# A change to a kernel

A Trainium2 kernel in raw Bass. Each change is traced through the code before it is run; then its result is given, and at the end why.

## The inputs

From the reference program:

~~~python
D_MODEL = 1024
BATCH = 1
SEQ = 256
DEPTH = 1
DEC_BATCH = 8
DEC_SEQ = 4
PAST_LEN = 2048
PAGE_SIZE = 128
H_A = 4
DK_A = 128
DV_A = 128
D_A = H_A * DK_A
DV_TOT_A = H_A * DV_A
HGRN_CHUNK = 64
H_B = 8
HD_B = 64
D_B = H_B * HD_B
LORA_W = 64
LORA_A = 64
LORA_G = 128
RW_START = 2 * D_A + 2 * DV_TOT_A
RW_COLS = 3 * D_B + LORA_W + LORA_A + LORA_G
GATE_START = RW_START + RW_COLS
D_IN = GATE_START + 2 * D_MODEL
N_EXPERTS = 32
TOP_K = 4
D_FF = 1024
SWIGLU_LIMIT = 7.0
SWIGLU_ALPHA = 1.702
MOE_BLOCK = 128
EPS = 1e-6
RWKV_GN_EPS = 64e-5
kernel_name = "hgrn2_rwkv7_gated_moe_decode_step"
_drawn_inputs = setup_inputs
def setup_inputs(seed: int = 0) -> dict:
    key = jax.random.key(seed)
    ks = jax.random.split(key, 32)
    def nrm(k, shape, scale):
        return jax.random.normal(k, shape, jnp.float32) * scale
    return {
        "x_prompt": nrm(ks[0], (BATCH, SEQ, D_MODEL), 1.0),
        "x_sample": nrm(ks[1], (DEC_BATCH, DEC_SEQ, D_MODEL), 1.0),
        "state_hgrn": nrm(ks[2], (DEPTH, DEC_BATCH, H_A, DK_A, DV_A), 0.5),
        "state_rwkv": nrm(ks[3], (DEPTH, DEC_BATCH, H_B, HD_B, HD_B), 0.3),
        "state_shift": nrm(ks[4], (DEPTH, DEC_BATCH, D_MODEL), 1.0),
        "norm1_w": 1.0 + nrm(ks[5], (DEPTH, D_MODEL), 0.02),
        "w_in": nrm(ks[6], (DEPTH, D_MODEL, D_IN), D_MODEL ** -0.5),
        "hgrn_lb_logits": nrm(ks[7], (DEPTH + 1, D_A), 0.5),
        "hgrn_gnorm_w": 1.0 + nrm(ks[8], (DEPTH, DV_A), 0.02),
        "rwkv_mu": jax.random.uniform(ks[9], (DEPTH, RW_COLS), jnp.float32),
        "rwkv_w0": nrm(ks[10], (DEPTH, D_B), 0.5),
        "rwkv_w2": nrm(ks[11], (DEPTH, LORA_W, D_B), 0.5 * LORA_W ** -0.5),
        "rwkv_a0": nrm(ks[12], (DEPTH, D_B), 0.1),
        "rwkv_a2": nrm(ks[13], (DEPTH, LORA_A, D_B), 0.5 * LORA_A ** -0.5),
        "rwkv_g2": nrm(ks[14], (DEPTH, LORA_G, D_B), LORA_G ** -0.5),
        "rwkv_k_k": 0.85 + nrm(ks[15], (DEPTH, D_B), 0.02),
        "rwkv_k_a": 1.0 + nrm(ks[16], (DEPTH, D_B), 0.02),
        "rwkv_r_k": nrm(ks[17], (DEPTH, H_B, HD_B), 0.1),
        "rwkv_ln_w": 1.0 + nrm(ks[18], (DEPTH, D_B), 0.02),
        "rwkv_ln_b": nrm(ks[19], (DEPTH, D_B), 0.02),
        "w_branch_a": nrm(ks[20], (DEPTH, DV_TOT_A, D_MODEL), DV_TOT_A ** -0.5),
        "w_branch_b": nrm(ks[21], (DEPTH, D_B, D_MODEL), D_B ** -0.5),
        "w_out": nrm(ks[22], (DEPTH, D_MODEL, D_MODEL), D_MODEL ** -0.5),
        "norm2_w": 1.0 + nrm(ks[23], (DEPTH, D_MODEL), 0.02),
        "router_w": nrm(ks[24], (DEPTH, D_MODEL, N_EXPERTS), D_MODEL ** -0.5),
        "router_b": nrm(ks[25], (DEPTH, N_EXPERTS), 0.01),
        "expert_w_gu": nrm(ks[26], (DEPTH, N_EXPERTS, D_MODEL, 2 * D_FF), D_MODEL ** -0.5),
        "expert_b_gu": nrm(ks[27], (DEPTH, N_EXPERTS, 2 * D_FF), 0.01),
        "expert_w_down": nrm(ks[28], (DEPTH, N_EXPERTS, D_FF, D_MODEL), D_FF ** -0.5),
        "expert_b_down": nrm(ks[29], (DEPTH, N_EXPERTS, D_MODEL), 0.01),
        "final_norm_w": 1.0 + nrm(ks[30], (D_MODEL,), 0.02),
    }
def setup_inputs(seed=0):
    import zlib
    import numpy as np
    out = dict(_drawn_inputs(seed))
    spreads = {}
    factors = {'rwkv_k_k': 3.53, 'expert_b_gu': 8.0, 'expert_b_down': 8.0, 'final_norm_w': 2.764}
    for name, (base, spread) in spreads.items():
        noise = np.random.default_rng([zlib.crc32(name.encode()), seed]).standard_normal(out[name].shape)
        drawn = base * np.exp(spread * noise) if base else spread * noise
        out[name] = __import__('jax').numpy.asarray(drawn.astype(out[name].dtype))
    for name, factor in factors.items():
        out[name] = (out[name] * factor).astype(out[name].dtype)
    return out
~~~

## The kernel

This version passes the check below. Parts that the changes do not touch are left out, as marked.

~~~python
from contextlib import ExitStack
import concourse.bass as bass
from concourse import mybir
P = 128
F32 = mybir.dt.float32
I32 = mybir.dt.int32
BF16 = mybir.dt.bfloat16
U32 = mybir.dt.uint32
ALU = mybir.AluOpType
ACT = mybir.ActivationFunctionType
AX = mybir.AxisListType
D = 1024
KT = D // P
NP_, NS = 256, 32
NB, TS = 8, 4
NT = NP_ + NS
NX = NT + NB
TILES = [(0, 128), (128, 128), (256, 32)]
HA, DA = 4, 128
# ... lines 20 to 30 left out
SLOTS = 64
# ... lines 32 to 36 left out
RING, CH = 12, 2048
RING_MIX = 4
CPC = 256
N_IN = 23
MIX_CHUNKS = N_IN + 4 + 4
GU, DN = 4, 2
ECH = GU + DN
WS = 8
def bcast(ap, shape):
    return ap.to_broadcast(shape)
def layer_kernel(nc, x_prompt, x_sample, state_hgrn, state_rwkv, state_shift, norm1_w, w_in, hgrn_lb_logits,
# ... lines 48 to 52 left out
    with ctx:
# ... lines 54 to 59 left out
        at = [0]
# ... lines 61 to 64 left out
        ident = take(128)
        ones64 = take(128)
        before = take(128)
        ones = take(128)
        rb_bc = take(32)
        off_mix = at[0]
        mask4 = take(512)
        lower = take(128)
# ... lines 73 to 84 left out
        stat = take(64)
# ... lines 86 to 96 left out
        hiT, hgT, vT = (tm[:, i * 1536:(i + 1) * 1536] for i in range(3))
# ... lines 98 to 101 left out
        PL, HR, ZR = scratch[:, 0:5952], scratch[:, 5952:11072], scratch[:, 11072:16384]
# ... lines 103 to 110 left out
        S_s, S0T = PL[:, 0:2048], PL[:, 2048:4096]
        PMs, u0 = PL[:, 4096:5120], PL[:, 5120:5376]
        rhs_s, U_s = PL[:, 5376:5504], PL[:, 5504:5632]
        bg, kg = PL[:, 5632:5760], PL[:, 5760:5888]
# ... lines 115 to 121 stand in the diff
        bnT, knT = fm[9][:, 0:256], fm[9][:, 256:512]
        s_all = arena[:, off3 + 3 * FM:off3 + 3 * FM + 9 * 256]
        gate = [fm[i] for i in (0, 1, 10, 11)]
        qm = fm[3]
        bank = [ctx.enter_context(nc.psum_tensor(f"bank{i}", [P, 512], F32)) for i in range(8)]
# ... lines 127 to 132 left out
        epsc = ltake(2)
        sgT = arena[:, off_lora:off_lora + 3 * 512]
        sq = arena[:, off_lora + 3 * 512:off_lora + 4 * 512]
# ... lines 136 to 177 left out
        def S(name):
            if name not in names:
                names[name] = sem(name)
            return names[name]
        counts = {}
        def done(ins, name):
            ins.then_inc(S(name), 1)
            counts[name] = counts.get(name, 0) + 1
            return counts[name]
        def done_wait(eng, ins, name):
            eng.wait_ge(S(name), done(ins, name))
# ... lines 189 to 196 left out
        def mix_chunk(n):
            s = (n + 3) % RING_MIX if n < N_IN + 6 else n - (N_IN + 6) + RING_MIX
            slot = ring[:, s * CH:(s + 1) * CH]
            if n < N_IN:
                return slot.rearrange("p (k c) -> p k c", k=KT), v_in[:, :, starts[n]:starts[n] + CPC]
            n -= N_IN
            src, k0 = [(ba, 0), (ba, 2), (bb, 0), (bb, 2), (wo, 0), (wo, 2), (wo, 4), (wo, 6)][n]
            return slot.rearrange("p (k c) -> p k c", k=2), src[:, k0:k0 + 2, :]
# ... lines 205 to 208 left out
        def w_load(eng, e, s):
            c = s % ECH
            src = v_gu[bass.ds(e, 1), c] if c < GU else v_dn[bass.ds(e, 1), c - GU]
            eng.dma_start(w_slots[s % WS], src.rearrange("e p c -> (e p) c")).then_inc(w_loaded[s % WS], 16)
# ... lines 213 to 228 left out
        smp_pe = step_counts(s0_T=4, scores=2, stack=2, u0=2, rhs=2, step=6, y=1, state=2, new_T=4)
        smp_act = step_counts(s0=4, stack=2, u0=2, rhs=2, out=4)
        smp_dve = step_counts(ins=1, mask=2, z=6, uexp=2, y=2, new=4)
        smp_pool = step_counts(masks=1, bias=4, vexp=2, decay=1)
# ... lines 233 to 238 stand in the diff
            for t, (o, n) in enumerate(TILES):
                src = x_prompt[0, o:o + n, :] if t < 2 else x_sample.rearrange("b t d -> (b t) d")
                sp.dma_start(xs[0:n, t, :], src).then_inc(S(f"x_loaded{t}"), 16)
            sp.dma_start(xn[NS:NS + NB, 2, :], state_shift[0]).then_inc(S("shift_loaded"), 16)
            for n in list(range(N_IN + 4)) + [N_IN + 6, N_IN + 7, N_IN + 4, N_IN + 5]:
                if n == N_IN + 6:
                    sp.wait_ge(S("oa_done"), 3)
                    for t, (o, rows) in enumerate(TILES):
                        src = x_prompt[0, o:o + rows, :] if t < 2 else x_sample.rearrange("b t d -> (b t) d")
                        sp.dma_start(xr[0:rows, t, :], src).then_inc(S("xr_loaded"), 16)
                    sp.dma_start(norm_bc, norm2_w.partition_broadcast(P)).then_inc(S("norm_loaded"), 16)
                    sp.wait_ge(S("rws_out"), 16 * NB)
                if n >= RING_MIX and n < N_IN + 6:
                    m = n - RING_MIX
                    if m < N_IN:
                        sp.wait_ge(S("pj_done"), pj_after(m))
                    else:
                        sp.wait_ge(S("branch"), 8)
                if n == 1:
                    sp.wait_ge(S("par_loaded"), 16 * 11)
                dst, src = mix_chunk(n)
                sp.dma_start(dst, src).then_inc(ring_loaded[n % RING_MIX] if n < N_IN + 6 else wo_loaded[n - N_IN - 6], 16)
            sp.wait_ge(S("merged"), 8)
            for x in (0, 2, 3):
                sp.dma_start(braw[NE * x:NE * x + NE, :], expert_b_gu[0]).then_inc(S("braw_loaded"), 16)
            sp.dma_start(bdn, expert_b_down[0]).then_inc(S("bdn_loaded"), 16)
            sp.wait_ge(S("rwp_out"), 16)
            for s in (0, 1, 2, 3, 5):
                w_load(sp, 0, s)
            sp.wait_ge(S("wo_done"), 1)
            w_load(sp, 0, 4)
            sp.wait_ge(S("wo_done"), 4)
            for s in (6, 7):
                w_load(sp, 1, s)
            sp.wait_ge(S("xn_done"), 6)
            sp.dma_start(norm_bc, final_norm_w.partition_broadcast(P)).then_inc(S("norm_loaded"), 16)
            for s in range(WS, QUAD * ECH):
                sp.wait_ge(w_used, s - WS + 1)
                w_load(sp, s // ECH, s)
            sp.wait_ge(S("blocks"), 1)
            with sp.Fori(1, sp.value_load(nblk[0:1, 1:2], min_val=NE // QUAD, max_val=BLOCKS // QUAD)) as quad:
                for j in range(QUAD):
                    e = sp.value_load(bt[0:1, bass.ds(quad * QUAD + j, 1)], min_val=0, max_val=NE - 1)
                    for s in range(j * ECH, (j + 1) * ECH):
                        sp.wait_ge(w_used, quad * (QUAD * ECH) + (s - WS + 1))
                        w_load(sp, e, s)
            for t, (o, rows) in enumerate(TILES):
                sp.wait_ge(S("xn_done"), 6 + t + 1)
# ... lines 287 to 293 stand in the diff
        @block.tensor
        def _(pe):
            mm = nc.tensor.matmul
            def chunk_ready(n):
                if n < N_IN + 6:
                    pe.wait_ge(ring_loaded[n % RING_MIX], 16 * (n // RING_MIX + 1))
                else:
                    pe.wait_ge(wo_loaded[n - N_IN - 6], 16)
            pe.wait_ge(S("ident"), 1)
# ... lines 303 to 317 left out
            xv = xnT.rearrange("p (k t) -> p k t", k=KT)
            def project(k, n, j, cols):
                slot, _ = mix_chunk(n)
# ... lines 321 to 324 left out
            def bank_free(k):
                if k >= E_BLOCK:
                    pe.wait_ge(S("pj_evac"), max(E_BLOCK, k - 1))
                elif k >= 4:
                    pe.wait_ge(S("pj_evac"), k - 3)
# ... lines 330 to 356 left out
            for n in range(11, 15):
                chunk_ready(n)
                slot, _ = mix_chunk(n)
# ... lines 360 to 389 left out
            gate_k = [E_BLOCK]
            def gate_tile():
                k = gate_k[0]
                if k >= E_BLOCK + 16:
                    return
                gate_k[0] += 1
                g = k - E_BLOCK
                n = 15 + g // 2
                if g % 2 == 0:
# ... lines 399 to 404 stand in the diff
                q, r = 2 * G + hh // 2, slice(64 * (hh % 2), 64 * (hh % 2) + 64)
                return q, r, slice(NS * hh, NS * hh + NS), q * NT + NP_
            def smp_scores():
                pe.wait_ge(S("smp_dve"), smp_dve["ins"] + 1)
                for G in range(2):
                    pe.wait_ge(S("smp_act"), smp_act["s0"] + G + 1)
                    for hh in range(4):
                        q, r, o, c0 = smp_head(G, hh)
# ... lines 413 to 415 left out
                for G in range(2):
                    pe.wait_ge(S("smp_act"), smp_act["s0"] + G + 3)
                    for hh in range(4):
                        q, r, o, c0 = smp_head(G, hh)
# ... lines 420 to 422 left out
                pe.wait_ge(S("pj_evac"), E_BLOCK)
                for G in range(2):
                    for b in range(NB):
                        for hh in range(4):
                            q, r, o, c0 = smp_head(G, hh)
# ... lines 428 to 431 left out
            def smp_solve():
                for G in range(2):
                    pe.wait_ge(S("smp_dve"), smp_dve["mask"] + G + 1)
# ... lines 435 to 438 left out
                    for hh in range(4):
                        q, r, o, c0 = smp_head(G, hh)
# ... lines 441 to 452 left out
                for G in range(2):
                    pe.wait_ge(S("smp_dve"), smp_dve["z"] + 4 + G + 1)
                    for hh in range(4):
                        q, r, o, c0 = smp_head(G, hh)
# ... lines 457 to 461 left out
            def smp_states():
                for G in range(2):
                    pe.wait_ge(S("smp_pool"), smp_pool["vexp"] + G + 1)
                    for hh in range(4):
                        q, r, o, c0 = smp_head(G, hh)
                        i = mm(bank[4 + q][r, :], stk[o, G * 192 + 128:G * 192 + 192], vexp_s[o, G * 512:(G + 1) * 512], start=True,
                               stop=False, skip_group_check=True)
                for G in range(2):
                    pe.wait_ge(S("smp_dve"), smp_dve["uexp"] + G + 1)
                    for hh in range(4):
                        q, r, o, c0 = smp_head(G, hh)
# ... lines 473 to 487 left out
            def f4(a, h, o, n):
                return a[:, h * NT + o:h * NT + o + n]
# ... lines 490 to 530 left out
            def hgrn_sample():
                pe.wait_ge(S("hg_o_evac"), 1)
# ... lines 533 to 564 left out
            def ob_sums(idx, src):
                n = 4 * NS if idx == 0 else 256
                done(mm(bank[3][:, 0:n], ones64, src[idx], start=True, stop=True), "ob_sums")
            pe.wait_ge(S("hg_o_evac"), 3)
            pe.wait_ge(S("hg_state"), 8)
            pe.wait_ge(S("rw_in"), 1)
            for u in range(4):
# ... lines 572 to 641 stand in the diff
                done(i, "rw_R")
                for hh in range(4):
                    out = bank[2][64 * (hh % 2):64 * (hh % 2) + 64, (hh // 2) * P:(hh // 2 + 1) * P]
                    h = 4 * G + hh
                    mm(out, wta[:, hh * P:hh * P + 64], PM[:, hh * 512 + P:hh * 512 + 256], start=(hh < 2), stop=False,
# ... lines 647 to 655 stand in the diff
                        mm(bank[4 + c][s:s + 64, hp * 64:(hp + 1) * 64], TA, bnT[r, hh * 64:(hh + 1) * 64],
                           start=(hh < 2), stop=True, skip_group_check=True)
                        out = bank[4 + c][s:s + 64, P + hp * 64:P + (hp + 1) * 64]
                        mm(out, knT[r, hh * 64:(hh + 1) * 64], vT[r, t * 512 + h * 64:t * 512 + (h + 1) * 64],
                           start=False, stop=False, skip_group_check=True)
                        i = mm(out, bnT[r, hh * 64:(hh + 1) * 64], W, start=False, stop=False, skip_group_check=True)
                    done(i, "rw_chunk")
                for c in range(4):
                    g = 4 * t + c
                    pe.wait_ge(S("rw_phi"), 4 * u + c + 1)
                    if c:
                        pe.wait_ge(S("rw_state"), 4 * u + c)
# ... lines 668 to 675 left out
                    for hh in range(4):
                        s, hp = 64 * (hh % 2), hh // 2
                        q = 2 * G + hp
                        i = mm(bank[2][s:s + 64, hp * P + C * c:hp * P + C * c + C],
# ... lines 680 to 688 stand in the diff
                i = nc.tensor.transpose(bank[4][0:64, q * P:(q + 1) * P], s_all[:, 8 * 256 + q * 64:8 * 256 + (q + 1) * 64], ident)
            done(i, "rw_end")
            pe.wait_ge(S("ob_rstd"), 4)
            ob_sums(4, y_buf)
            pe.wait_ge(S("oa_done"), 3)
            for t in range(3):
                rows = TILES[t][1]
# ... lines 696 to 699 left out
            pe.wait_ge(S("pj_evac"), E_BLOCK + 16)
            for br in range(2):
# ... lines 702 to 707 left out
                for j in range(KT):
# ... lines 709 to 711 left out
                    for kt in range(4):
                        slot, _ = mix_chunk(N_IN + 2 * br + kt // 2)
# ... lines 714 to 716 left out
                    if n == 2:
                        pe.wait_ge(S("ob_sq"), 5)
# ... lines 719 to 724 left out
            def w_out_tile(t, parts):
                o, rows = TILES[t]
                for kt in range(KT):
                    if t == 2 and kt % 2 == 0:
                        chunk_ready(N_IN + 4 + kt // 2)
                    slot, _ = mix_chunk(N_IN + 4 + kt // 2)
                    if t == 2:
                        pe.wait_ge(S("merged"), kt + 1)
# ... lines 733 to 815 left out
            def pe_pair(quad, p, first=False):
                i = quad * 2 + p
                for x in range(2):
                    s0 = (2 * p + x) * ECH
# ... lines 820 to 879 left out
        def _(act):
            def fn(out, in_, f, **kw):
                return nc.scalar.activation(out, in_, f, **kw)
            nc.scalar.preload_act_table_set("natural_log_exp_and_others")
            r = 0
            for a in (rwkv_mu[0], rwkv_w0[0], rwkv_a0[0], rwkv_k_k[0], rwkv_k_a[0], None, hgrn_lb_logits[0], hgrn_lb_logits[1],
                      rwkv_ln_w[0], rwkv_ln_b[0]):
                src = rwkv_r_k[0].rearrange("(q h) n -> q (h n)", q=4) if a is None else a.rearrange("(r p) -> r p", p=P)
# ... lines 888 to 891 left out
            xv = xnT.rearrange("p (k t) -> p k t", k=KT)
# ... lines 893 to 944 left out
            def evac_ig(k):
                act.wait_ge(S("pj_done"), k + 1)
                if k < 30:
                    dst, m = (hiT, hgT)[(k - 22) // 4], (k - 22) % 4
# ... lines 949 to 965 left out
            done_wait(act, fn(fm[5], fm[5], ACT.Ln), "act_step")
# ... lines 967 to 970 left out
            act.wait_ge(S("pj_evac"), 18)
# ... lines 972 to 974 left out
            act.wait_ge(S("pj_evac"), 22)
# ... lines 976 to 1014 left out
            gate_k = [E_BLOCK]
            def gate_evac():
                k = gate_k[0]
                if k >= E_BLOCK + 16:
                    return
                gate_k[0] += 1
                g = k - E_BLOCK
                act.wait_ge(S("pj_done"), k + 1)
                done(fn(gate[g // 4][:, (g % 4) * NT:(g % 4 + 1) * NT], bank[g % 2][:, 0:NT], ACT.Exp, scale=-1.0), "pj_evac")
            act.wait_ge(S("hg_in"), 1)
            for g in range(3):
                gate_evac()
            for q in range(4):
# ... lines 1028 to 1033 stand in the diff
                done(fn(ktT[0:rows, :], bank[2][0:rows, :], ACT.Copy), "hg_kT_evac")
                if t == 1:
                    act.wait_ge(S("hg_scores"), 3)
                    for g in range(3):
                        gate_evac()
                act.wait_ge(S("hg_o"), n3 + 1)
                if t < 2:
                    i = fn(oH[:, t * 512:(t + 1) * 512], bank[2][:, :], ACT.Copy)
                else:
# ... lines 1043 to 1075 stand in the diff
            def ob_rstd(idx):
                n = 4 * NS if idx == 0 else 256
                act.wait_ge(S("ob_sums"), 2 * idx + 2)
                done_wait(act, fn(sq_buf[idx], bank[3][:, 0:n], ACT.Ln, scale=1.0 / DB, bias=epsc[:, 1:2]), "act_step")
                done(fn(sq_buf[idx], sq_buf[idx], ACT.Exp, scale=-0.5), "ob_rstd")
# ... lines 1081 to 1115 stand in the diff
               .then_inc(S("rwp_out"), 16)
            for t, (o, rows) in enumerate(TILES):
                act.wait_ge(S("gated_T"), t + 1)
                done(fn(oaT.rearrange("p (q t) -> p q t", q=4)[:, :, o:o + rows],
                        bank[5 + t].rearrange("p (q t) -> p q t", q=4)[:, :, 0:rows], ACT.Copy), "gated_T_evac")
            ob_square(4)
            ob_rstd(4)
            def residual_norm(t, wo):
# ... lines 1124 to 1129 left out
                else:
                    for out, c in acc(t):
                        i = fn(res2[r, c], out, ACT.Copy)
                    done_wait(act, i, "act_step")
                    for h in range(2):
                        i = fn(sq2[r, h * 512:(h + 1) * 512], res2[r, h * 512:(h + 1) * 512], ACT.Square, accum_out=st3[r, 4 + h:5 + h])
                done_wait(act, i, "act_step")
                done_wait(act, fn(st3[r, 6 + t:7 + t], st3[r, 2 * t:2 * t + 1], ACT.Identity, bias=st3[r, 2 * t + 1:2 * t + 2]), "act_step")
                done_wait(act, fn(st3[r, 9 + t:10 + t], st3[r, 6 + t:7 + t], ACT.Ln, scale=1.0 / D, bias=epsc[r, 0:1]), "act_step")
# ... lines 1139 to 1159 left out
            fn(xg4, picked4, ACT.Copy).then_inc(S("xg_evac"), 1)
            act.wait_ge(S("wT"), 1)
            fn(wT, bank[0][0:NE, 0:NT], ACT.Copy).then_inc(S("wT_evac"), 1)
            act.wait_ge(S("picked_T"), 1)
            fn(xT, bank[6][:, :], ACT.Copy).then_inc(S("rows_evac"), 1)
            act.wait_ge(S("blocks"), 1)
            nc.scalar.preload_act_table_set("sigmoid_and_others")
            def act_pair(i):
                for x in range(2):
                    if x == 1:
                        act.wait_ge(S("gt_T"), i + 1)
                        act.wait_ge(S("added"), i + 1)
                        fn(GT, bank[6][:, 0:NT], ACT.Copy).then_inc(S("gt_evac"), 1)
                    act.wait_ge(S("glu_ready"), i * 2 + x + 1)
                    fn(sig, glu, ACT.Sigmoid, scale=ALPHA).then_inc(S("sig_ready"), 1)
                    act.wait_ge(S("picked"), i * 2 + x + 2)
                    fn(xg4, picked4, ACT.Copy).then_inc(S("xg_evac"), 1)
                    def rows_T():
                        act.wait_ge(S("picked_T"), i * 2 + x + 2)
                        fn(xT, bank[6][:, :], ACT.Copy).then_inc(S("rows_evac"), 1)
# ... lines 1180 to 1182 left out
                    fn(actT, bank[0][:, :], ACT.Copy).then_inc(S("actT_evac"), 1)
# ... lines 1184 to 1186 left out
                    fn(yo[64 * x:64 * x + 64, 0:512], bank[1][0:64, :], ACT.Copy).then_inc(S("y_evac"), 1)
# ... lines 1188 to 1194 left out
        def _(dve):
            v = nc.vector
            def step(ins, name="dve_step"):
                done_wait(dve, ins, name)
# ... lines 1199 to 1220 left out
            for k in range(14):
# ... lines 1222 to 1225 left out
                dst = quarter(fm[k // 4], k % 4) if k < 12 else (waT, glT)[k - 12]
# ... lines 1227 to 1294 left out
            for s, (n, mid) in enumerate(((C, C // 2 - 1), (TS, TS // 2 - 1))):
                src, dst = chunks(fm[9])[s], chunks(fm[3])[s]
# ... lines 1297 to 1319 left out
            for G in range(2):
                dve.wait_ge(S("smp_pe"), smp_pe["scores"] + G + 1)
# ... lines 1322 to 1347 left out
            def hg_mask(n3, t):
                dve.wait_ge(S("hg_scores"), n3 + 1)
# ... lines 1350 to 1386 left out
                    step(v.tensor_tensor(a, a, bank[6 + g].rearrange("p (b v) -> p b v", b=4), ALU.add), "hg_upd")
            hg_mask(2, 1)
            hg_states(1)
            dve.wait_ge(S("hg_o_evac"), 3)
# ... lines 1391 to 1402 stand in the diff
                                               in1=hgT[0:n, a], op0=ALU.mult, op1=ALU.mult)
                step(i, "oa_done")
            def ob_center(idx):
                n = 4 * NS if idx == 0 else 256
                dve.wait_ge(S("ob_sums"), 2 * idx + 1)
                step(v.scalar_tensor_tensor(out=y_buf[idx], in0=bank[3][:, 0:n], scalar=-1.0 / DB, in1=y_buf[idx], op0=ALU.mult,
                                            op1=ALU.add), "ob_c")
            def ob_final(idx):
                q0, nq, o, n = (0, 4, NP_, NS) if idx == 0 else (2 * ((idx - 1) % 2), 2, P * ((idx - 1) // 2), P)
                y = y_buf[idx]
                cols = [slice((q0 + q) * NT + o, (q0 + q) * NT + o + n) for q in range(nq)]
                dve.wait_ge(S("ob_rstd"), idx + 1)
                step(v.tensor_tensor(y, y, sq_buf[idx], ALU.mult))
                dve.wait_ge(S("smp_pool"), smp_pool["bias"] + 4)
                for q in range(nq):
                    i = v.scalar_tensor_tensor(out=y[:, q * n:(q + 1) * n], in0=y[:, q * n:(q + 1) * n], scalar=pc(par, 42 + q0 + q),
                                               in1=bv[:, cols[q]], op0=ALU.mult, op1=ALU.add)
                step(i)
# ... lines 1421 to 1452 stand in the diff
                                     rt, ALU.add), "rw_R_evac")
                for c in range(4):
                    dve.wait_ge(S("rw_chunk"), 4 * u + c + 1)
# ... lines 1456 to 1461 stand in the diff
                    dve.wait_ge(S("rw_chain"), 4 * u + c + 1)
                    a = (g + 1) * 256 + 2 * G * 64
                    step(v.tensor_tensor(s_all[:, a:a + P].rearrange("p (q v) -> p q v", q=2),
                                         bank[4 + c][:, P:2 * P].rearrange("p (q v) -> p q v", q=2),
                                         bcast(gr[:, 2 * G:2 * G + 2, g:g + 1], [P, 2, 64]), ALU.mult), "rw_state")
                dve.wait_ge(S("rw_y"), u + 1)
                step(v.tensor_copy(y_buf[u + 1], bank[2][:, 0:256]), "rw_y_evac")
            ob_center(4)
            for n in range(16):
                dve.wait_ge(S("branch"), n + 1)
                dve.wait_ge(S("sgate"), n // 4 + 1)
                dst, sg = mT[:, (n % 8) * NT:(n % 8 + 1) * NT], quarter(gate[n // 4], n % 4)
# ... lines 1474 to 1480 left out
            def onehot(out, c0, w, slots, weights=None):
                for t, (o, rows) in enumerate(TILES):
                    dst, src, s1 = out[0:rows, t * w + c0:t * w + c0 + SLOTS], ramp[0:rows, 0:SLOTS], slots[0:rows, t:t + 1]
# ... lines 1484 to 1612 left out
            def step(ins, name="pool_step"):
                done_wait(pool, ins, name)
# ... lines 1615 to 1742 left out
~~~

## The check

Each version is built for the chip and then run in the instruction-level simulator with its race detector on. The run must end, and the outputs must be finite and agree with the reference within bounds. A version can fail by a data race, a semaphore race, a deadlock, NaN or inf, wrong values, a read of memory that it has not written, or a refusal by the build. The simulator fills memory that was never written with NaN and refuses most reads of bytes that still belong to an earlier tile.

## Change 1, to the kernel above

~~~diff
--- before.py
+++ after.py
@@ -115,7 +115,7 @@
         stk, vexp_s, uexp_s = HR[:, 0:384], HR[:, 3584:4608], HR[:, 1536:2560]
         ktT, aT, sH, oH = HR[:, 0:512], HR[:, 512:1024], HR[:, 1024:3584], HR[:, 3584:5120]
         s0h, vexp = ZR[:, 0:4096], ZR[:, 4096:5120]
-        yaT, wta, Qm, Xm = HR[:, 0:512], HR[:, 512:1024], HR[:, 2560:3072], HR[:, 3072:3584]
+        yaT, Qm = HR[:, 0:512], HR[:, 512:1024]
         y_buf = [y_smp] + [HR[:, 1024 + 256 * (u % 2):1280 + 256 * (u % 2)] for u in range(4)]
         sq_buf = [HR[:, 1536:1536 + 4 * NS]] + [HR[:, 1536 + 256 * ((u + 1) % 2):1792 + 256 * ((u + 1) % 2)] for u in range(4)]
         PM, PQ, phi, Rh = ZR[:, 0:2048], ZR[:, 2048:4096], ZR[:, 4096:4608], ZR[:, 4608:4864]
@@ -233,6 +233,12 @@
         def pj_after(n):
             return 2 * (n + 1) if n < 11 else E_BLOCK if n < 15 else E_BLOCK + 2 * (n - 14)
         E_BLOCK = 31
+        WHOLE = 7
+        FILL = (("Y1", 1), ("A0", 2), ("A1", 2), ("A2", 2), ("A3", 2), ("A4", 2), ("Y", 1), ("c0", 1), ("c1", 1), ("c2", 1), ("c3", 3))
+        FILL_U = sum(n for _, n in FILL)
+        def gate_products(u, site):
+            x = [name for name, _ in FILL].index(site)
+            return KT * WHOLE + u * FILL_U + sum(n for _, n in FILL[:x + 1])
         @block.sync
         def _(sp):
             sp.dma_start(norm_bc[0:1, :], norm1_w).then_inc(S("norm_loaded"), 16)
@@ -287,7 +293,8 @@
                 dst = y_prompt[0, o:o + rows, :] if t < 2 else y_sample.rearrange("b t d -> (b t) d")
                 sp.dma_start(dst, xr[0:rows, t, :]).then_inc(S("y_out"), 16)
             sp.wait_ge(S("shift_out"), 32)
-            sp.wait_ge(S("hgrn_out"), 32)
+            sp.wait_ge(S("hgrn_out"), 16)
+            sp.wait_ge(S("hgrnp_out"), 16)
             sp.wait_ge(S("rws_out"), 16 * NB)
             sp.wait_ge(S("rwp_out"), 16)
             sp.wait_ge(S("y_out"), 48)
@@ -399,6 +406,20 @@
                     chunk_ready(n)
                 bank_free(k)
                 project(k, n, g % 2, NT)
+            gate_m = [KT * WHOLE]
+            def fill(u, site):
+                while gate_m[0] < gate_products(u, site):
+                    g, kt = gate_m[0] // KT, gate_m[0] % KT
+                    gate_m[0] += 1
+                    if kt == 0:
+                        if g % 2 == 0:
+                            chunk_ready(15 + g // 2)
+                        bank_free(E_BLOCK + g)
+                    slot, _ = mix_chunk(15 + g // 2)
+                    i = mm(bank[g % 2][:, 0:NT], slot[:, kt, (g % 2) * P:(g % 2 + 1) * P], xv[:, kt, 0:NT],
+                           start=(kt == 0), stop=(kt == KT - 1))
+                    if kt == KT - 1:
+                        done(i, "pj_done")
             vR, At, Rt, Bn, Kn = fm[2], fm[5], fm[6], fm[7], fm[8]
             AR = arena[:, off3 + 5 * FM:off3 + 7 * FM].rearrange("p (a t) -> p a t", a=2)
             def smp_head(G, hh):
@@ -572,70 +593,91 @@
                 t, G = u // 2, u % 2
                 o = 128 * t
                 if u:
-                    pe.wait_ge(S("rw_y_evac"), u)
                     pe.wait_ge(S("ob_rstd"), u)
-                for q in range(2):
-                    for a, src in enumerate((At, Bn, Kn, vR)):
-                        i = nc.tensor.transpose(bank[2 + a // 2][:, (a % 2) * 256 + q * P:(a % 2) * 256 + (q + 1) * P],
-                                                f4(src, 2 * G + q, o, P), ident)
-                done(i, "rw_T")
-                if u:
-                    pe.wait_ge(S("rw_state"), 4 * u)
-                for hh in range(4):
+                def lower_scores(hh):
                     q, r = 2 * G + hh // 2, slice(64 * (hh % 2), 64 * (hh % 2) + 64)
                     c0 = q * NT + o
-                    ar = AR[r, :, c0:c0 + P]
-                    b = bank[4 + hh]
-                    mm(b[:, 0:256], Bn[r, c0:c0 + P], ar, start=True, stop=True)
-                    done(mm(b[:, 256:512], Kn[r, c0:c0 + P], ar, start=True, stop=True), "rw_scores")
-                pe.wait_ge(S("rw_T_evac"), u + 1)
-                for hh in range(4):
+                    return mm(bank[3][:, hh * P:(hh + 1) * P], At[r, c0:c0 + P], Bn[r, c0:c0 + P], start=True, stop=True)
+                def scores(hh, x):
                     q, r = 2 * G + hh // 2, slice(64 * (hh % 2), 64 * (hh % 2) + 64)
                     c0 = q * NT + o
-                    i = mm(bank[2 + hh % 2][:, (hh // 2) * P:(hh // 2 + 1) * P], At[r, c0:c0 + P], Bn[r, c0:c0 + P],
-                           start=True, stop=True)
-                done(i, "rw_L")
-                gate_tile()
-                for lev in range(4):
-                    if lev == 0:
-                        pe.wait_ge(S("rw_masked"), 6 * (u + 1))
-                    else:
-                        pe.wait_ge(S("rw_sq_evac"), 4 * u + lev)
-                    src, dst = (PQ[:, 0:1024], PQ[:, 1024:2048])[::1 if lev % 2 else -1]
+                    if u and x == 0:
+                        pe.wait_ge(S("rw_state"), 4 * (u - 1) + hh + 1)
+                    return mm(bank[4 + hh][:, 256 * x:256 * (x + 1)], (Bn, Kn)[x][r, c0:c0 + P], AR[r, :, c0:c0 + P], start=True, stop=True)
+                lower_scores(0)
+                scores(1, 0)
+                done(lower_scores(2), "rw_L")
+                scores(0, 0)
+                done(scores(1, 1), "rw_scores")
+                done(scores(0, 1), "rw_scores")
+                pe.wait_ge(S("rw_L"), 2 * u + 1)
+                lower_scores(1)
+                done(lower_scores(3), "rw_L")
+                scores(2, 0)
+                scores(3, 0)
+                done(scores(2, 1), "rw_scores")
+                done(scores(3, 1), "rw_scores")
+                if u:
+                    pe.wait_ge(S("rw_y_evac"), u)
+                for x, (s0, s1) in enumerate(((At, Bn), (Kn, vR))):
+                    if x:
+                        pe.wait_ge(S("rw_lower"), u + 1)
+                    for q in range(2):
+                        for y, src in enumerate((s0, s1)):
+                            i = nc.tensor.transpose(bank[2 + x][:, y * 256 + q * P:y * 256 + (q + 1) * P], f4(src, 2 * G + q, o, P), ident)
+                    done(i, "rw_T")
+                def square(lev):
+                    src = PQ[:, 0:1024] if lev % 2 else PQ[:, 1024:2048]
                     for hh in range(4):
                         if lev == 0:
+                            pe.wait_ge(S("rw_masked"), 4 * u + (2, 1, 3, 4)[hh])
                             Pm, Q = PM[:, hh * 512:hh * 512 + P], Qm[:, hh * P:(hh + 1) * P]
                         else:
+                            if hh % 2 == 0:
+                                pe.wait_ge(S("rw_sq_evac"), 8 * u + 2 * (lev - 1) + hh // 2 + 1)
                             Pm, Q = src[:, hh * 256:hh * 256 + P], src[:, hh * 256 + P:(hh + 1) * 256]
                         b, c0 = bank[4 + hh // 2], (hh % 2) * 256
+                        i = mm(b[:, c0:c0 + P], Q, Pm, start=True, stop=True)
                         if lev < 3:
-                            mm(b[:, c0:c0 + P], Q, Pm, start=True, stop=True)
-                        i = mm(b[:, c0 + P:c0 + 256], Pm, Q, start=True, stop=True)
-                    done(i, "rw_sq")
+                            i = mm(b[:, c0 + P:c0 + 256], Pm, Q, start=True, stop=True)
+                        if hh % 2:
+                            done(i, "rw_sq")
+                def apply(lev):
                     if lev == 0:
-                        ob_sums(u, y_buf)
-                    if lev == 2:
-                        pe.wait_ge(S("ob_sq"), u + 1)
-                        ob_sums(u, sq_buf)
-                    if lev < 2:
-                        gate_tile()
-                    pe.wait_ge(S("rw_sq_evac"), 4 * u + lev + 1)
-                    pe.wait_ge(S("rw_X"), 5 * u + lev + 1)
+                        pe.wait_ge(S("rw_Y1_evac"), u + 1)
+                    else:
+                        pe.wait_ge(S("rw_rhs"), 5 * u + lev)
+                        pe.wait_ge(S("rw_sq_evac"), 8 * u + 2 * lev)
+                    src = PQ[:, 0:1024] if lev % 2 else PQ[:, 1024:2048]
                     for hh in range(4):
-                        i = mm(bank[6][:, hh * P:(hh + 1) * P], dst[:, hh * 256 + P:(hh + 1) * 256],
-                               Xm[:, hh * P:(hh + 1) * P], start=True, stop=True)
-                    done(i, "rw_XQ")
+                        Pm = src[:, hh * 256:hh * 256 + P] if lev else PM[:, hh * 512:hh * 512 + P]
+                        i = mm(bank[6][:, hh * P:(hh + 1) * P], Pm, yaT[:, hh * P:(hh + 1) * P], start=True, stop=True)
+                    done(i, "rw_apply")
+                square(0)
+                pe.wait_ge(S("rw_T_evac"), 2 * (u + 1))
                 for hh in range(4):
                     i = mm(bank[7][:, hh * 64:(hh + 1) * 64], PM[:, hh * 512 + 256:hh * 512 + 384],
                            vT[:, t * 512 + (4 * G + hh) * 64:t * 512 + (4 * G + hh + 1) * 64], start=True, stop=True)
                 done(i, "rw_Y1")
-                pe.wait_ge(S("rw_X"), 5 * u + 5)
-                pe.wait_ge(S("rw_Y1_evac"), u + 1)
-                for hh in range(4):
-                    i = mm(bank[6][:, hh * P:(hh + 1) * P], Xm[:, hh * P:(hh + 1) * P], yaT[:, hh * P:(hh + 1) * P],
-                           start=True, stop=True)
-                done(i, "rw_WT")
-                pe.wait_ge(S("rw_WT_evac"), u + 1)
+                ob_sums(u, y_buf)
+                fill(u, "Y1")
+                apply(0)
+                fill(u, "A0")
+                square(1)
+                apply(1)
+                fill(u, "A1")
+                square(2)
+                apply(2)
+                fill(u, "A2")
+                pe.wait_ge(S("ob_sq"), u + 1)
+                ob_sums(u, sq_buf)
+                square(3)
+                apply(3)
+                fill(u, "A3")
+                apply(4)
+                fill(u, "A4")
+                pe.wait_ge(S("rw_rhs"), 5 * (u + 1))
+                wta = yaT
                 for hh in range(4):
                     i = mm(bank[7][64 * (hh % 2):64 * (hh % 2) + 64, (hh // 2) * P:(hh // 2 + 1) * P],
                            wta[:, hh * P + 64:(hh + 1) * P], PM[:, hh * 512 + P:hh * 512 + 256], start=True, stop=True)
@@ -647,9 +689,11 @@
                        skip_group_check=True)
                     mm(out, vT[:, t * 512 + h * 64:t * 512 + (h + 1) * 64], PM[:, hh * 512 + 384:hh * 512 + 512],
                        start=False, stop=False, skip_group_check=True)
-                pe.wait_ge(S("rw_R_evac"), u + 1)
+                fill(u, "Y")
                 for c in range(4):
                     r = slice(C * c, C * c + C)
+                    if c == 3:
+                        pe.wait_ge(S("rw_R_evac"), u + 1)
                     for hh in range(4):
                         h, s, hp = 4 * G + hh, 64 * (hh % 2), hh // 2
                         W, TA = wta[r, hh * P:hh * P + 64], wta[r, hh * P + 64:(hh + 1) * P]
@@ -680,9 +724,9 @@
                                s_all[s:s + 64, g * 256 + q * 64:g * 256 + (q + 1) * 64],
                                Rh[s:s + 64, hp * P + C * c:hp * P + C * c + C], start=False, stop=True,
                                skip_group_check=True)
-                done(i, "rw_y")
-            while gate_k[0] < E_BLOCK + 16:
-                gate_tile()
+                    if c == 3:
+                        done(i, "rw_y")
+                    fill(u, f"c{c}")
             pe.wait_ge(S("rw_state"), 16)
             pe.wait_ge(S("rw_y_evac"), 4)
             for q in range(4):
@@ -1028,6 +1072,13 @@
                 act.wait_ge(S("smp_pe"), smp_pe["new_T"] + q + 1)
                 done(fn(S0T.rearrange("p (b q c) -> p b q c", b=4, q=4)[:, :, q, :], bank[4 + q].rearrange("p (b c) -> p b c", b=4),
                         ACT.Copy), "smp_act")
+            halves = [(slice(0, P), slice(0, 1024)), (slice(0, NS), slice(1024, 1536))]
+            def oa_squares(t):
+                rows = TILES[t][1]
+                for h in range(HA):
+                    c = t * 512 + h * P
+                    i = fn(sq[0:rows, h * P:(h + 1) * P], oH[0:rows, c:c + P], ACT.Square, accum_out=stat[0:rows, 4 * t + h:4 * t + h + 1])
+                done_wait(act, i, "act_step")
             for n3, t in enumerate((0, 2, 1)):
                 act.wait_ge(S("hg_kT"), n3 + 1)
                 rows = TILES[t][1]
@@ -1043,33 +1094,43 @@
                     for h in range(HA):
                         i = fn(oH[0:NS, 1024 + h * P:1024 + (h + 1) * P], bank[4][NS * h:NS * h + NS, 0:P], ACT.Copy)
                 done(i, "hg_o_evac")
+                act.wait_ge(S("hg_o_evac"), n3 + 1)
+                if t == 0:
+                    oa_squares(0)
+                    act.wait_ge(S("pj_evac"), E_BLOCK)
+                    for r, c in halves:
+                        i = fn(sgT[r, c], hgT[r, c], ACT.Exp, scale=-1.0)
+                    done_wait(act, i, "act_step")
                 if t == 2:
                     gate_evac()
+                    oa_squares(2)
+                    for r, c in halves:
+                        i = fn(sgT[r, c], sgT[r, c], ACT.Ln, bias=ones[r, 0:1])
+                    done_wait(act, i, "act_step")
+                    for r, c in halves:
+                        i = fn(sgT[r, c], sgT[r, c], ACT.Exp, scale=-1.0)
+                    done_wait(act, i, "act_step")
                     act.wait_ge(S("hg_upd"), 8)
                     act.dma_start(hgrn_s[0].rearrange("b h k v -> k (b h) v"), s0h.rearrange("p (b h v) -> p (b h) v", b=NB, h=HA))\
                        .then_inc(S("hgrn_out"), 16)
             act.wait_ge(S("hg_state"), 8)
             act.dma_start(hgrn_p[0, 0].rearrange("h k v -> k h v"), sH[:, 3 * 512:4 * 512].rearrange("p (h v) -> p h v", h=HA))\
-               .then_inc(S("hgrn_out"), 16)
+               .then_inc(S("hgrnp_out"), 16)
+            oa_squares(1)
             both = [(slice(0, P), 0, 2), (slice(0, NS), 2, 3)]
-            def oa_factors():
-                act.wait_ge(S("pj_evac"), E_BLOCK)
-                for t, (o, rows) in enumerate(TILES):
-                    for h in range(HA):
-                        c = t * 512 + h * P
-                        i = fn(sq[0:rows, h * P:(h + 1) * P], oH[0:rows, c:c + P], ACT.Square, accum_out=stat[0:rows, 4 * t + h:4 * t + h + 1])
-                    done_wait(act, i, "act_step")
-                for r, t0, t1 in both:
-                    i = fn(sgT[r, t0 * 512:t1 * 512], hgT[r, t0 * 512:t1 * 512], ACT.Exp, scale=-1.0)
-                    i = fn(stat[r, 12 + 4 * t0:12 + 4 * t1], stat[r, 4 * t0:4 * t1], ACT.Ln, scale=1.0 / DA, bias=epsc[r, 0:1])
-                done_wait(act, i, "act_step")
-                for r, t0, t1 in both:
-                    i = fn(sgT[r, t0 * 512:t1 * 512], sgT[r, t0 * 512:t1 * 512], ACT.Ln, bias=ones[r, 0:1])
-                done_wait(act, i, "act_step")
-                for r, t0, t1 in both:
-                    fn(sgT[r, t0 * 512:t1 * 512], sgT[r, t0 * 512:t1 * 512], ACT.Exp, scale=-1.0)
-                    i = fn(stat[r, 24 + 4 * t0:24 + 4 * t1], stat[r, 12 + 4 * t0:12 + 4 * t1], ACT.Exp, scale=-0.5)
-                done(i, "oa_in")
+            for r, t0, t1 in both:
+                i = fn(stat[r, 12 + 4 * t0:12 + 4 * t1], stat[r, 4 * t0:4 * t1], ACT.Ln, scale=1.0 / DA, bias=epsc[r, 0:1])
+            done_wait(act, i, "act_step")
+            for r, t0, t1 in both:
+                i = fn(stat[r, 24 + 4 * t0:24 + 4 * t1], stat[r, 12 + 4 * t0:12 + 4 * t1], ACT.Exp, scale=-0.5)
+            done(i, "oa_in")
+            def gate_evacs(u, site):
+                while gate_k[0] < E_BLOCK + gate_products(u, site) // KT:
+                    gate_evac()
+            def gate_sigmoid(u):
+                act.wait_ge(S("pj_evac"), E_BLOCK + 4 * (u + 1))
+                done_wait(act, fn(gate[u], gate[u], ACT.Ln, bias=ones[:, 0:1]), "act_step")
+                done(fn(gate[u], gate[u], ACT.Exp, scale=-1.0), "sgate")
             def ob_square(idx):
                 act.wait_ge(S("ob_c"), idx + 1)
                 done(fn(sq_buf[idx], y_buf[idx], ACT.Square), "ob_sq")
@@ -1081,35 +1142,38 @@
             ya = yaT.rearrange("p (h c) -> p h c", h=4)
             for u in range(4):
                 t, G = u // 2, u % 2
-                act.wait_ge(S("rw_T"), u + 1)
+                c = t * 512 + 256 * G
+                act.wait_ge(S("rw_T"), 2 * u + 1)
                 fn(ya[:, :, 64:128], bank[2][:, 0:256].rearrange("p (h c) -> p h c", h=4), ACT.Copy)
-                fn(bnT, bank[2][:, 256:512], ACT.Copy)
+                done(fn(bnT, bank[2][:, 256:512], ACT.Copy), "rw_T_evac")
+                act.wait_ge(S("rw_T"), 2 * u + 2)
                 fn(knT, bank[3][:, 0:256], ACT.Copy)
-                c = t * 512 + 256 * G
                 done(fn(vT[:, c:c + 256], bank[3][:, 256:512], ACT.Copy), "rw_T_evac")
-                gate_evac()
-                for lev in range(4):
-                    act.wait_ge(S("rw_sq"), 4 * u + lev + 1)
-                    d0 = 1024 * ((lev + 1) % 2 == 0)
+                def square_evac(lev):
+                    d0 = 1024 if lev % 2 else 0
                     for x in range(2):
+                        act.wait_ge(S("rw_sq"), 8 * u + 2 * lev + x + 1)
                         src, dst = bank[4 + x][:, :], PQ[:, d0 + 512 * x:d0 + 512 * (x + 1)]
                         if lev == 3:
-                            src, dst = (v.rearrange("p (h c) -> p h c", h=2)[:, :, P:2 * P] for v in (src, dst))
-                        i = fn(dst, src, ACT.Copy)
-                    done(i, "rw_sq_evac")
-                    if lev < 2:
-                        gate_evac()
-                    if lev == 1:
-                        ob_square(u)
-                    if lev == 3:
-                        ob_rstd(u)
-                act.wait_ge(S("rw_WT"), u + 1)
-                done(fn(wta, bank[6][:, :], ACT.Copy), "rw_WT_evac")
-                act.wait_ge(S("pj_evac"), E_BLOCK + 4 * (u + 1))
-                done_wait(act, fn(gate[u], gate[u], ACT.Ln, bias=ones[:, 0:1]), "act_step")
-                done(fn(gate[u], gate[u], ACT.Exp, scale=-1.0), "sgate")
-                if u == 0:
-                    oa_factors()
+                            src, dst = (v.rearrange("p (h c) -> p h c", h=2)[:, :, 0:P] for v in (src, dst))
+                        done(fn(dst, src, ACT.Copy), "rw_sq_evac")
+                square_evac(0)
+                gate_evacs(u, "Y1")
+                gate_evacs(u, "A0")
+                square_evac(1)
+                gate_evacs(u, "A1")
+                ob_square(u)
+                square_evac(2)
+                gate_evacs(u, "A2")
+                square_evac(3)
+                ob_rstd(u)
+                gate_evacs(u, "A3")
+                gate_evacs(u, "A4")
+                if u < 3:
+                    gate_sigmoid(u)
+                for site in ("Y", "c0", "c1", "c2", "c3"):
+                    gate_evacs(u, site)
+            gate_sigmoid(3)
             act.wait_ge(S("rw_end"), 1)
             done_wait(act, fn(PM[0:64, 0:512], bank[4][0:64, :], ACT.Copy), "rwp_end")
             act.dma_start(rwkv_p[0, 0].rearrange("h v k -> v h k"), PM[0:64, 0:512].rearrange("p (h k) -> p h k", h=HB))\
@@ -1391,12 +1455,16 @@
             step(v.memset(s_all[:, 0:256], 0.0), "rw_in")
             def heads(a, t, n, h=HB):
                 return a[0:n, t * 512:(t + 1) * 512].rearrange("p (h c) -> p h c", h=h)
-            def gate_a(t):
+            def gate_a_sigmoid(t):
                 n = TILES[t][1]
                 c = slice(t * 512, (t + 1) * 512)
                 dve.wait_ge(S("oa_in"), 1)
                 step(v.tensor_tensor(hgT[0:n, c], hgT[0:n, c], sgT[0:n, c], ALU.mult))
+            def gate_a_norm(t):
+                n = TILES[t][1]
                 step(v.tensor_tensor(heads(hgT, t, n, HA), heads(hgT, t, n, HA), bcast(gn_bc[0:n, :].unsqueeze(1), [n, HA, DA]), ALU.mult))
+            def gate_a(t):
+                n = TILES[t][1]
                 for h in range(HA):
                     a = slice(t * 512 + h * DA, t * 512 + (h + 1) * DA)
                     i = v.scalar_tensor_tensor(out=oH[0:n, a], in0=oH[0:n, a], scalar=stat[0:n, 24 + 4 * t + h:25 + 4 * t + h],
@@ -1421,32 +1489,36 @@
                 dve.wait_ge(S("g_evac"), 4)
                 ob3, g3 = (a.rearrange("p (q t) -> p q t", q=4)[:, q0:q0 + nq, o:o + n] for a in (obT, gF))
                 step(v.tensor_tensor(ob3, y.rearrange("p (q t) -> p q t", q=nq), g3, ALU.mult), "ob_done")
-            Q4 = Qm.rearrange("p (a b c) -> p a b c", a=2, b=2)
             PM4 = PM.rearrange("p (h c) -> p h c", h=4)
-            X4 = Xm.rearrange("p (h c) -> p h c", h=4)
+            def mask(hh):
+                step(v.tensor_tensor(PM4[:, hh, :], bank[4 + hh][:, :], mask4, ALU.mult), "rw_masked")
             for u in range(4):
                 t, G = u // 2, u % 2
                 if u == 0:
-                    dve.wait_ge(S("hgrn_out"), 32)
-                else:
-                    gate_a(u - 1)
-                for hh in range(4):
-                    dve.wait_ge(S("rw_scores"), 4 * u + hh + 1)
-                    step(v.tensor_tensor(PM4[:, hh, :], bank[4 + hh][:, :], mask4, ALU.mult), "rw_masked")
-                dve.wait_ge(S("rw_L"), u + 1)
-                for x in range(2):
-                    step(v.tensor_tensor(Q4[:, :, x, :], bank[2 + x][:, 0:256].rearrange("p (a c) -> p a c", a=2),
-                                         bcast(lower.unsqueeze(1), [P, 2, P]), ALU.mult), "rw_masked")
-                step(v.tensor_tensor(X4, PM4[:, :, 0:P], bcast(ident.unsqueeze(1), [P, 4, P]), ALU.add), "rw_X")
-                for lev in range(4):
-                    dve.wait_ge(S("rw_XQ"), 4 * u + lev + 1)
-                    step(v.tensor_tensor(Xm, Xm, bank[6][:, :], ALU.add), "rw_X")
-                    if lev == 0:
-                        ob_center(u)
+                    dve.wait_ge(S("hgrn_out"), 16)
+                dve.wait_ge(S("rw_scores"), 4 * u + 1)
+                mask(1)
+                dve.wait_ge(S("rw_L"), 2 * u + 2)
+                step(v.tensor_tensor(Qm.rearrange("p (h c) -> p h c", h=4), bank[3].rearrange("p (h c) -> p h c", h=4),
+                                     bcast(lower.unsqueeze(1), [P, 4, P]), ALU.mult), "rw_lower")
+                dve.wait_ge(S("rw_scores"), 4 * u + 2)
+                mask(0)
+                dve.wait_ge(S("rw_scores"), 4 * u + 4)
+                mask(2)
+                mask(3)
                 dve.wait_ge(S("rw_Y1"), u + 1)
                 step(v.tensor_copy(yaT.rearrange("p (h c) -> p h c", h=4)[:, :, 0:64],
                                    bank[7][:, 0:256].rearrange("p (h c) -> p h c", h=4)), "rw_Y1_evac")
-                ob_final(u)
+                ob_center(u)
+                for lev in range(5):
+                    dve.wait_ge(S("rw_apply"), 5 * u + lev + 1)
+                    step(v.tensor_tensor(yaT, yaT, bank[6][:, :], ALU.add), "rw_rhs")
+                    if u < 3 and lev == 0:
+                        gate_a_sigmoid(u)
+                    if u < 3 and lev == 1:
+                        gate_a_norm(u)
+                if u < 3:
+                    gate_a(u)
                 dve.wait_ge(S("rw_R"), u + 1)
                 rt = fm[6].rearrange("p (q t) -> p q t", q=4)[:, 2 * G:2 * G + 2, 128 * t:128 * t + 128]
                 step(v.tensor_tensor(Rh.rearrange("p (q t) -> p q t", q=2), bank[7][:, 0:256].rearrange("p (q t) -> p q t", q=2),
@@ -1456,6 +1528,7 @@
                     step(v.tensor_tensor(phi[:, c * P:(c + 1) * P].rearrange("p (q c) -> p q c", q=2),
                                          bank[4 + c][:, 0:P].rearrange("p (q c) -> p q c", q=2),
                                          bcast(eye64.unsqueeze(1), [P, 2, 64]), ALU.add), "rw_phi")
+                ob_final(u)
                 gr = gamR.rearrange("p (q c) -> p q c", q=4)
                 for c in range(4):
                     g = 4 * t + c
~~~

### Trace

**Step 1, hunks in order.**
- Aliases: `yaT`=HR[0:512], `Qm`=HR[512:1024]; `wta`, `Xm` and the old `Qm` at HR[2560:3072] go.
- `FILL`, `WHOLE`, `gate_products`: constants for gate products.
- SP tail: `hgrn_out` 32 becomes `hgrn_out` 16 plus `hgrnp_out` 16.
- PE `fill`: gate matmuls in parts, banks 0/1, `pj_done`.
- PE loop over u: lower products in bank 3, scores in banks 4-7, transposes in banks 2/3, squares in 4/5, applies in 6, Y1 in 7; new `rw_lower`, `rw_apply`, `rw_rhs`; `rw_L`, `rw_T`, `rw_sq` get finer counts.
- PE chunk loop: `rw_R_evac` wait moves to c==3; `rw_y` moves inside; fills added.
- ACT: oa factors (`sq`, `sgT`, `stat`) spread over the HGRN loop; the `hgrn_p` DMA increments `hgrnp_out`.
- ACT loop: half evacuations, `gate_evacs`, `gate_sigmoid`.
- DVE: `gate_a` in three pieces; mask order 1,0,2,3; in-place `yaT` adds; `ob_final` later; wait `hgrn_out` 16.

**Step 2, fill counts.** The FILL sum is 1+2·5+1+1+1+1+3 = 18. 56+4·18 = 128 = 16 tiles of 8. ACT evacuates 3+3+1 = 7 tiles before the loop, matching `WHOLE`; the PE's early calls are left out. The first fill is g=7, odd, whose chunk 18 was readied by g=6. `bank_free(E_BLOCK+g)` waits for `pj_evac` ≥ k-1, so tile g-2 has been read. `gate_sigmoid(u)` at A4: u=0 has 56+11=67, 8 tiles, needs 4; u=2 has 56+36+11=103, 12 tiles, needs 12; u=3 runs after all 16. Could ACT block before an evacuation that the PE needs? Each `square_evac(lev)` ahead of a site reads a square that the PE issues before that site's fill, and `ob_rstd` reads sums issued before A3. No cycle appears.

**Step 3, bank 3 and row tiles.** `lower_scores(0)` and (2) use rows 0:64, (1) and (3) rows 64:128, all into bank 3. The Trainium skill, in its PSUM page, says different row tiles must not write one bank together. `pe.wait_ge(S("rw_L"), 2 * u + 1)` stands between the pairs. Scores of each head keep one row tile per bank. Transposes into bank 3 wait for `rw_lower` u+1, `ob_sums` for `rw_T_evac` 2(u+1), and the next u's lower products for `ob_rstd` u. The second `ob_sums` follows `ob_sq`, itself after `ob_c`. Each reader is ordered.

**Step 4, banks 4-7 and masks.** At u=1, scores(hh,0) waits for `rw_state` hh+1, the last read of bank 4+hh. DVE masks 1,0,2,3 give `rw_masked` 1,2,3,4; `(2, 1, 3, 4)[hh]` agrees. Head 0's wait at 2 also covers Qm, because DVE's waited `rw_lower` step lies between masks 1 and 0. Bank 5 is written at hh=2, after mask 1. `apply(0)` in bank 6 follows mask 2, and Y1 in bank 7 follows mask 3. Chunk c=3 reuses bank 7 after `rw_R_evac`; c=0,1 follow the level-3 evacuations that `apply(4)` waited for (8u+8); c=2 follows `rw_rhs` 5(u+1).

**Step 5, algebra and PQ halves.** Is the solve the same? Pm holds M transposed and Q holds M. Qᵀ·Pm is the transpose of M², and Pmᵀ·Q is M². Apply adds Pmᵀ·yaT, for M, M², M⁴, M⁸, M¹⁶: with 32-row chunks the five commuting factors complete the inverse. Level 0 evacuates to PQ[0:1024], level 1 to [1024:2048], level 2 to [0:1024], level 3 to [1024:2048]. `square(1)` and `apply(1)` read the low half before `square(2)` is issued; the PE completes matmuls in order, so level 2's overwrite is safe. Level 3 fills only the P half, the half that `apply(4)` reads. Values agree.

**Step 6, yaT and Qm over ktT and aT.** HGRN's matmul reads of those bytes precede `rw_T` and `rw_L` on the PE, and the new writers wait for those. W and TA keep columns 0:64 and 64:128. In place, each add waits for `rw_apply`, and each next apply for `rw_rhs`.

**Step 7, DVE and ACT order.** `ob_final(u)` runs between `rw_phi` and `rw_state`; the PE issues all four chunks before it needs `rw_state`, and ACT's `ob_rstd(u)` precedes. y_buf and sq_buf alternate; `ob_center(u)` comes after `ob_final(u-2)`. oa squares read oH after `hg_o_evac` n3+1; `stat` and `sgT` steps are waited before `oa_in`. sgT is now written earlier, over `off_lora`; the lora reads there are in left-out lines. All three `gate_a` trips run, so `oa_done` reaches 3.

**Step 8, the hgrn_p DMA.** It reads `sH[:, 3 * 512:4 * 512]`, HR[2560:3072]. The before-version made DVE wait for `hgrn_out` 32 at u=0, so everything behind DVE's chain was behind this read. Now DVE waits only for the s0h store, enough for PM and PQ. The new name `hgrnp_out` is waited for once, in SP's tail, and no unchanged line can name it. Who writes HR[2560:3072] meanwhile? Qm left it; y_buf and sq_buf end at 2048. But scratch is 16384 columns, exactly WS·CH. `mix_chunk` places chunks 29 and 30 in ring slots 4 and 5, after `rws_out`, the store from PL; `w_load` of slots 0,1,2,3,5 waits for `rwp_out`, whose source is PM in ZR. These waits fit scratch being the ring's last eight slots. HR[2560:3072] is scratch 8512:9024, in its fifth 2048-column slot, which an expert load would then overwrite. The lines that define `w_slots` and `scratch` are left out, so this is an inference from waits and sizes.

**Step 9, does anything else order that overwrite?** SP's loads follow `merged`, `rwp_out` and `wo_done`. ACT issued the hgrn_p store before the rwkv_p store, but issue order is not completion. The Trainium skill's DMA page says completion is not FIFO per issuing engine, and that only a DMA's full count shows it done. No engine waits for `hgrnp_out` before the weight loads. The read and the later DMA write are therefore unordered by any printed semaphore.

**Step 10, weighing.** The new solve, PSUM handovers and counts close. The forecast is a data race between the hgrn_p store's read of HR[2560:3072] and a later weight load into those bytes. It depends on the hidden overlay and on the detector not taking one queue as ordered, so a pass stays possible; the earlier sgT write is a smaller risk.

Verdict before the run: it fails with a data race (chance of passing: 42 in 100).

### Result

The version passed the check.

## Why change 1 passed

A near version failed with a data race:

~~~text
PsumBankConflict: PSUM bank conflict (core 0): PE WRITE(bank3) and the earlier PE WRITE(bank3) both use PSUM bank 3, partitions 0-31, and nothing orders them: the earlier instruction is PE instruction #698 and engine PE is only synchronized with PE instructions through #695. PSUM collision: two Tensor Engine matmuls from different row tiles (stationary operands at SBUF partitions 0 and 64, tiling mode 64x128) write the same PSUM bank quadrant (partitions 0-127 and 0-127) without ordering. The PE array runs different row tiles of one tiling mode concurrently; on trn2 this is NRT error 1004 (PSUM_COLLISION) at 4 or more fp32 columns per matmul and silently wrong sums at 1-2 columns.
[cut]
~~~

From that version to this one:

~~~diff
--- before.py
+++ after.py
@@ -607,8 +607,9 @@
                 lower_scores(0)
                 scores(1, 0)
-                lower_scores(2)
+                done(lower_scores(2), "rw_L")
                 scores(0, 0)
                 done(scores(1, 1), "rw_scores")
                 done(scores(0, 1), "rw_scores")
+                pe.wait_ge(S("rw_L"), 2 * u + 1)
                 lower_scores(1)
                 done(lower_scores(3), "rw_L")
@@ -1498,5 +1499,5 @@
                 dve.wait_ge(S("rw_scores"), 4 * u + 1)
                 mask(1)
-                dve.wait_ge(S("rw_L"), u + 1)
+                dve.wait_ge(S("rw_L"), 2 * u + 2)
                 step(v.tensor_tensor(Qm.rearrange("p (h c) -> p h c", h=4), bank[3].rearrange("p (h c) -> p h c", h=4),
                                      bcast(lower.unsqueeze(1), [P, 4, P]), ALU.mult), "rw_lower")
~~~

The change most easily breaks at bank 3. `lower_scores(hh)` now sends all four heads' products there. Heads 0 and 2 read `At`, `Bn` at partitions 0:64, heads 1 and 3 at 64:128: two row tiles writing one bank. The deciding rule is in the Trainium skill's PSUM page and in the message: different row tiles of one tiling mode must not write one bank quadrant together; software must order them.

Before the change, `bank[2 + hh % 2]` gave each row tile its own bank.

Here `done(lower_scores(2), "rw_L")` and `pe.wait_ge(S("rw_L"), 2 * u + 1)` hold `lower_scores(1)` until heads 0 and 2 have finished; matmuls complete in program order, so head 2's increment covers head 0. The second increment brings the count to 2u+2, which DVE awaits before reading bank 3.

The near version lacked that increment and wait. Its message reports PE writes to bank3 from partitions 0 and 64 with nothing ordering them: likely head 1's product against head 2's, since no operands are named. The rest of the difference is the matching DVE count. The scores avoid the clash because each head has its own bank, `bank[4 + hh]`.

On a chip. No chip run of this version is shown, and a pass in the simulator leaves that open.

The trace in hindsight. Step 3 found and closed the place the near version broke. Steps 8 to 10 went wrong by turning an inferred overlay into the forecast: `w_slots` over the ring's last eight slots. If `w_slots` takes them in order, the printed code contradicts that map. `mix_chunk` puts chunks 29 and 30, still weights for `w_out_tile`, in ring slots 4 and 5, yet `w_load(sp, 0, s)` for s = 0 and 1 waits for no `wo_done`; only s = 4 waits for `wo_done` 1 and s = 6, 7 for `wo_done` 4. In that order, loads 0 and 1 could overwrite unread chunks in the kernel that already passed. Working that out would have shown that the map was not established, so no pair of conflicting accesses was either.

Step 9 was also wrong that no printed semaphore bears on the read. The hazard is a read followed by a later write, and the DMA page it cites says that, within one queue of one SDMA engine, a later descriptor's completion shows that an earlier one has finished reading. The rwkv_p store follows the hgrn_p store on the ACT queue, their 64 and 128 partitions both give 16 engines by that page's rule, and SP waits for `rwp_out` 16 before its first `w_load`. So the read is over before any expert load.

The passing version was not reported for a race on HR[2560:3072]. Whether those bytes are ever reloaded stays open; the pass does not settle it.

To carry over. When matmuls from different row tiles of one tiling mode are regrouped into one PSUM bank quadrant, check that a semaphore wait or an explicit drain separates the row tiles and that every reader's count follows any added increment. Before forecasting an overlay race, test the assumed slot map against the other users of the same slots.
